# A change to a kernel

A Trainium2 kernel in raw Bass. Each change is traced through the code before it is run; then its result is given, and at the end why.

## The inputs

From the reference program:

~~~python
D_MODEL = 1024
BATCH = 1
SEQ = 512
DEPTH = 2
HEAD_DIM = 64
SWA_HEADS = 6
SWA_WIDTH = SWA_HEADS * HEAD_DIM
DILATED_BRANCHES = ((128, 1), (512, 4), (2048, 16))
SWA_BLOCK = 128
S5_CHANNELS = 256
S5_GROUP = 16
S5_GROUPS = S5_CHANNELS // S5_GROUP
S5_STATE = 64
S5_DT_MIN = 1e-3
S5_DT_MAX = 1e-1
MLA_HEADS = 6
MLA_NOPE = 64
MLA_ROPE = 32
MLA_QK = MLA_NOPE + MLA_ROPE
MLA_V = 64
MLA_WIDTH = MLA_HEADS * MLA_V
MLA_Q_LORA = 256
MLA_KV_LORA = 128
ROPE_THETA = 10000.0
ATTN_BLOCK = 128
D_MIX = SWA_WIDTH + S5_CHANNELS + MLA_WIDTH
IN_SPLITS = (SWA_WIDTH, SWA_WIDTH, SWA_WIDTH, S5_CHANNELS, MLA_Q_LORA, MLA_KV_LORA, MLA_ROPE)
IN_COLS = 3 * SWA_WIDTH + S5_CHANNELS + MLA_Q_LORA + MLA_KV_LORA + MLA_ROPE
T5_BUCKETS = 32
T5_MAX_DISTANCE = 2048
PEER_KEYS = 128
PEER_EXPERTS = PEER_KEYS * PEER_KEYS
PEER_HEADS = 8
PEER_TOPK = 16
PEER_DKEY = 256
PEER_BLOCK = 128
EPS = 1e-6
kernel_name = "hybrid_swa_s5_mla_peer_trunk"
~~~

The reference program's inputs, by name, type and shape:

~~~text
x: float32 [1, 512, 1024]
c: float32 [1, 1024]
w_in: float32 [2, 1024, 1824]
w_out: float32 [2, 1024, 1024]
mix_gain: float32 [2, 1024]
norm1_gain: float32 [2, 1024]
norm2_gain: float32 [2, 1024]
w_ada: float32 [2, 1024, 6144]
b_ada: float32 [2, 6144]
rel_bias: float32 [6, 32]
swa_q_gain: float32 [2, 64]
swa_k_gain: float32 [2, 64]
mla_q_lora_gain: float32 [2, 256]
mla_kv_lora_gain: float32 [2, 128]
w_uq: float32 [2, 256, 576]
w_ukv: float32 [2, 128, 768]
mla_q_gain: float32 [2, 96]
mla_k_gain: float32 [2, 96]
s5_a_re: float32 [2, 16, 64]
s5_a_im: float32 [2, 16, 64]
s5_b_re: float32 [2, 16, 64, 16]
s5_b_im: float32 [2, 16, 64, 16]
s5_c_re: float32 [2, 16, 16, 64]
s5_c_im: float32 [2, 16, 16, 64]
s5_d: float32 [2, 256]
s5_log_dt: float32 [2, 16]
w_glu: float32 [2, 256, 256]
b_glu: float32 [2, 256]
peer_wq: float32 [2, 1024, 2048]
peer_subkeys: float32 [2, 8, 2, 128, 128]
peer_u: float32 [2, 16384, 1024]
peer_v: float32 [2, 16384, 1024]
~~~

## The kernel

This version passes the check below. Parts that the changes do not touch are left out, as marked.

~~~python
import itertools
import math
from contextlib import ExitStack
import numpy as np
import concourse.bass as bass
from concourse import mybir
ALU = mybir.AluOpType
ACT = mybir.ActivationFunctionType
AX = mybir.AxisListType
F32 = mybir.dt.float32
I32 = mybir.dt.int32
U32 = mybir.dt.uint32
P = 128
D = 1024
KD = D // P
S = 512
T = S // P
DEPTH = 2
TILES = DEPTH * T
# ... lines 20 to 23 left out
GROUPS = 16
STATE = 64
GC = 16
SJ = GROUPS * STATE // P
# ... lines 28 to 35 left out
PH = 8
TOPK = 16
SLOTS = PH * TOPK
BATCH = 2
STEEP = 4
STAIR = STEEP * TOPK + (TOPK - STEEP) * STEEP
GROUPS_OF = [(1, 1, 2, 2, 2)] + [(BATCH,) * (PH // BATCH)] * (TILES - 1)
# ... lines 43 to 49 stand in the diff
EPS = 1e-6
BUCKETS = 32
# ... lines 52 to 65 left out
WIDE = 256
# ... lines 67 to 81 left out
    mult = sum(((dist >= 0) & (dist % dil == 0) & (dist <= window)).astype(np.float32)
               for window, dil in BRANCHES)
# ... lines 84 to 106 left out
class Link:
    def __init__(self, eng, own):
        self.eng, self.own, self.count = eng, own, {}
    def mark(self, ins, sem=None):
        sem = sem or self.own
        n = self.count[sem.name] = self.count.get(sem.name, 0) + 1
        ins.then_inc(sem, 1)
        return n
    def __call__(self, ins, sem=None):
        n = self.mark(ins, sem)
        self.eng.wait_ge(sem or self.own, n)
# ... lines 118 to 120 left out
        self.due = next(work, None)
# ... lines 122 to 125 left out
AHEAD = (4, 0, 1, 2, 3)
# ... lines 127 to 133 left out
def clocks():
    start, phase = [-LEAD], [0]
    for j in range(1, TILES + 1):
        start.append(max(phase[j - 1], start[j - 1] + PERIOD))
        phase.append(max(phase[j - 1] + PAIRS, start[j] + READY) if j < TILES else None)
    return start, phase
LEAD = 58
READY = 58
PERIOD = 64
LATE = PH - BATCH
ROUTE_AT, ROUTE_TURN, ROUTE_RATES = 44.5, 56.5, (3.2, 1.9)
HEAD_COSTS, LOT_COSTS = (1.7, 1.7, 3.3), (1.0, 2.2, 3.4)
LATE_AT = (0, 1, 2, 4, 5, 6, 8, 10, 12)
LATE_GATE = 9
START, PHASE = clocks()
CROWDED = 14
def plain_pairs(m):
    return sum(m_ % PAIRS >= CROWDED for m_ in range(m + 1))
def at(j, step):
    return START[j] + step + (2 if step >= 4 else 0)
def early_lots(j):
    return lots_of(j)[:-1] if j + 1 < TILES else lots_of(j)
# ... lines 156 to 184 left out
def build(nc, a, out):
    outer = ExitStack()
    with outer:
        def sem(name):
            return outer.enter_context(nc.semaphore(name))
        top = FLOOR
        def place(name, shape, dt=F32, offset=None):
            nonlocal top
            size = -(-4 * math.prod(shape[1:]) // 32) * 32
            if offset is None:
                offset = top
                top += size
# ... lines 197 to 203 stand in the diff
        HT = place("HT", [P, KD, P])
        YT, SQ5, G5, YB = (place(s, [P, 2, P], offset=aside + 1024 * i) for i, s in enumerate(("YT", "SQ5", "G5", "YB")))
        KTS = place("KTS", [P, 3, S])
        KTM = place("KTM", [QK, HEADS, S])
        VS = place("VS", [P, T, SWA])
# ... lines 209 to 216 left out
        SKT = place("SKT", [P, 2, 2 * P])
# ... lines 218 to 228 left out
        MODC = place("MODC", [P, 2, 2, KD])
# ... lines 230 to 235 left out
        RN = place("RN", [P, 2])
        NMX = place("NMX", [P, 4])
        DEN = place("DEN", [P, 2 * HEADS])
        RDN = place("RDN", [P, 2 * HEADS])
        Y, SQY, TH, G, W = (place(f"v_{s}", [P, (RING + 1) // 2, 2]) for s in ("y", "sq", "th", "g", "w"))
        SU = place("SU", [P, BATCH])
        eye = CPK[:, CP_EYE:CP_EYE + P]
        SEL = CPK[:, CP_SEL:CP_SEL + P]
        ring = [ringbuf[:, b, :] for b in range(RING)]
        ONE = place("ONE", [P, 8])
        base = top
        ZB = [place(f"ZB{i}", [P, 4, P], offset=base + 2048 * i) for i in range(7)]
        PB = place("PB", [P, 2, S], offset=base)
        PT = place("PT", [P, 2, S], offset=base + 4096)
        BM = place("BM", [P, 2, S], offset=base + 8192)
# ... lines 251 to 254 left out
        CT = place("CT", [P, 3, P], offset=base + 18432)
        QM = place("QM", [P, HEADS, QK], offset=base + 19968)
        KC = place("KC", [P, HEADS, QK], offset=base + 22272)
        UT = place("UT", [P, 2, P], offset=base + 24576)
        PRJ = place("PRJ", [P, 1184], offset=base + 25600)
        R7 = place("R7", [P, 7, ROPE], offset=base + 30336)
        HM = place("HM", [P, D], offset=base + 31232)
        KR = place("KR", [P, 1, ROPE], offset=base + 35328)
        BRI = place("BRI", [P, 2, SJ, 32], offset=base + 18432)
        BBS = place("BBS", [P, 2, SJ, 32], offset=base + 20480)
        BT = place("BT", [P, SJ, 32], offset=base + 22528)
        S5P = place("S5P", [P, 3, SJ], offset=base + 35328)
        STP = place("STP", [P, P], offset=base + 35456)
        K5 = place("K5", [P, 14, SJ], offset=base + 35968)
        SC = place("SC", [P, 2 * LATE, KEYS], offset=base)
        T1 = place("T1", [P, 2 * PH, TOPK], offset=base + 8192)
        I1 = place("I1", [P, 2 * PH, TOPK], U32, offset=base + 9216)
        I1f = place("I1f", [P, 2 * PH, TOPK], offset=base + 10240)
        B1 = place("B1", [P, PH, TOPK], offset=base + 11264)
        BC = place("BC", [P, PH, TOPK], U32, offset=base + 11776)
        EQ = place("EQ", [P, LOT, TOPK], offset=base + 12288)
        CA = place("CA", [P, STAIR], offset=base + 16384)
        B2 = place("B2", [P, 2, LOT], U32, offset=base + 17408)
        B2f = place("B2f", [P, 2, LOT], offset=base + 17920)
        EX = place("EX", [P, 2, LOT], offset=base + 18432)
        late_at = base + 24576
        EQL = place("EQL", [P, LOT, TOPK], offset=late_at)
        T1L = place("T1L", [P, 2 * BATCH, TOPK], offset=late_at + 2048)
        I1L = place("I1L", [P, 2 * BATCH, TOPK], U32, offset=late_at + 2304)
        I1fL = place("I1fL", [P, 2 * BATCH, TOPK], offset=late_at + 2560)
        B1L = place("B1L", [P, BATCH, TOPK], offset=late_at + 2816)
        BCL = place("BCL", [P, BATCH, TOPK], U32, offset=late_at + 2944)
        B2L = place("B2L", [P, 2, LOT], U32, offset=late_at + 3072)
        B2fL = place("B2fL", [P, 2, LOT], offset=late_at + 3328)
        EXL = place("EXL", [P, 2, LOT], offset=late_at + 3584)
        CAL = place("CAL", [P, STAIR], offset=late_at + 3840)
        QP = place("QP", [P, 2, WIDE], offset=base + 18944)
        SIDES = place("SIDES", [P, 2, 2, S], offset=base + 18944)
        rows = nc.alloc_sbuf_tensor_at("rows", [BUCKETS + 2, TOEP], F32, offset=FLOOR + 0)
        sel = nc.alloc_sbuf_tensor_at("sel", [BUCKETS + 2, HEADS + 1], F32, offset=FLOOR + 2560)
        wr = nc.alloc_sbuf_tensor_at("wr", [HEADS + 1, TOEP], F32, offset=FLOOR + 3136)
# ... lines 296 to 300 left out
        PS = outer.enter_context(nc.psum_tensor("PS", [P, 8, 512], F32))
        toep = nc.dram_tensor("toep", (HEADS + 1, TOEP), F32, kind="Internal").ap()
        skew = nc.dram_tensor("skew", (HEADS + 1, P, TOEP + 1), F32, kind="Internal").ap()
        xend = nc.dram_tensor("xend", (T, P, D), F32, kind="Internal").ap()
        ahead = nc.dram_tensor("ahead", (len(AHEAD), P, WIDE), F32, kind="Internal").ap()
        dve_step, act_step, route_step, gate_set = sem("dve_step"), sem("act_step"), sem("route_step"), sem("gate_set")
        consts, bias_in, lp_in, s5b_in, gb_in = (sem(s) for s in ("consts", "bias_in", "lp_in", "s5b_in", "gb_in"))
        rel_in, bias_rows, bias_copied, bias_stored, skew_in, exp_c, cbc_in = (
            sem(s) for s in ("rel_in", "bias_rows", "bias_copied", "bias_stored", "skew_in", "exp_c", "cbc_in"))
        w_in = [sem(f"w_in{b}") for b in range(2 + FIRST)]
        sk_in = [sem(f"sk_in{b}") for b in range(2)]
        bm_in = [sem(f"bm_in{b}") for b in range(2)]
        bm0_in = sem("bm0_in")
        ring_in = [sem(f"ring_in{b}") for b in range(RING)]
        w_done = sem("w_done")
        keep_in, keep_done = sem("keep_in"), sem("keep_done")
        ad_dot, ad_ev, ad_mm, ad_out, ad_gain, modc = (
            sem(s) for s in ("ad_dot", "ad_ev", "ad_mm", "ad_out", "ad_gain", "modc"))
        k_act, k_dve, bw_tp, bw_ev, tab_f, tab = (sem(f"s5_{s}") for s in ("k_act", "k_dve", "bw_tp", "bw_ev", "tab_f", "tab"))
# ... lines 320 to 325 stand in the diff
        n1_ss, n1_rs, n1_h, n1_tp, n1_ev = (sem(f"n1_{s}") for s in ("ss", "rs", "h", "tp", "ev"))
        u_ev, bu_mm, rotated, prod, y_mm, s5_y, s5_sq, s5_z, s5_th, s5_g, s5_gate, s5_yb = (
            sem(f"s5_{s}") for s in ("u_ev", "bu_mm", "rotated", "prod", "y_mm", "y", "sq", "z", "th", "g", "gate", "yb"))
        carried = sem("s5_carried")
        yb_tp, yb_ev, wi_ev = sem("yb_tp"), sem("yb_ev"), sem("wi_ev")
        sq_c, sq_q, at_rs, cn, cq_tp, ct_ev, swa_n, swa_tp, swa_ev, sq3, v_ev, prep_used, mla_n, mla_tp, mla_ev = (
            sem(f"at_{s}") for s in ("sq_c", "sq_q", "rs", "cn", "cq_tp", "ct_ev", "swa_n", "swa_tp", "swa_ev", "sq3",
                                     "v_ev", "prep_used", "mla_n", "mla_tp", "mla_ev"))
        lg, lmax, pexp, ptp, pev, omm, at_fin = (sem(f"at_{s}") for s in ("lg", "lmax", "pexp", "ptp", "pev", "omm", "fin"))
        mx_ss, mx_rs, mx_n, mx_tp, mx_ev, wo_res = (sem(f"mx_{s}") for s in ("ss", "rs", "n", "tp", "ev", "res"))
        n2_ss, n2_h, n2_tp, n2_ev = (sem(f"n2_{s}") for s in ("ss", "h", "tp", "ev"))
        q_mm, q_ev, s_ev, s_mm = sem("q_mm"), sem("q_ev"), sem("s_ev"), sem("s_mm")
        g_in, g_exp, idx_done = sem("g_in"), sem("g_exp"), sem("idx_done")
        dotted, squared, gated, diag_in, summed = (sem(f"v_{s}") for s in ("dotted", "squared", "gated", "diag_in", "summed"))
        sides_lo, sides_hi, folded, x_done = (sem(f"f_{s}") for s in ("sides_lo", "sides_hi", "folded", "x_done"))
# ... lines 341 to 348 left out
        slot, turn, before, held = [], [], [], {}
# ... lines 350 to 359 left out
        def ahead_sums(r):
            return (XM, H2)[r % 2][:, 1, :]
# ... lines 362 to 372 stand in the diff
            if c[2] // 4 < 2:
# ... lines 374 to 376 left out
        def ada_kept(eng, m):
            if ada_order[m][2] // 4 == 4:
                eng.wait_ge(ad_gain, gain_count[m])
            else:
                eng.wait_ge(ad_out, out_count[m])
        def sp_program(sp):
# ... lines 383 to 401 left out
            def keep(l):
                if l:
                    sp.wait_ge(keep_done, KEPT * T * l)
# ... lines 405 to 426 left out
            def load_s5(l):
                sp.dma_start(S5P[:, :, :].rearrange("p i j -> p (i j)"), a["p_s5a"][l]).then_inc(s5b_in, 16)
                sp.dma_start(STP[:, :], a["c_steps"]).then_inc(s5b_in, 16)
                sp.dma_start(BRI[:, :, :, :].rearrange("p c j g -> p (c j g)"), a["p_s5b"][l]).then_inc(s5b_in, 16)
                sp.dma_start(CW[:, :, :, :].rearrange("p c j g -> p (c j g)"), a["p_s5c"][l]).then_inc(s5b_in, 16)
            def store_f(k):
                sp.wait_ge(x_done, k + 1)
                dst = xend[k] if k < T else out[0, (k - T) * P:(k - T + 1) * P, :]
                sp.dma_start(dst, HM[:, :]).then_inc(xf_out, 16)
            def load_x(j):
# ... lines 437 to 440 left out
                else:
                    sp.wait_ge(xf_out, 16 * (j - T + 1))
                    src = xend[j - T]
                sp.dma_start(XM[:, j % 2, :], src).then_inc(xm_in, 16)
# ... lines 445 to 458 left out
            load_s5(0)
# ... lines 460 to 466 stand in the diff
            chunk(order[7])
            chunks_ahead(3)
            for q in range(4):
                sp.dma_start(NG[32 * q:32 * q + 32, :],
                             a["norm2_gain"][1, q * WIDE:(q + 1) * WIDE].partition_broadcast(32)).then_inc(ng_in, 16)
# ... lines 472 to 477 left out
            sp.dma_start(bass.AP(skew.tensor, 0, [[TOEP + 1, P], [P * (TOEP + 1), HEADS + 1], [1, TOEP]]),
                         bass.AP(toep.tensor, 0, [[0, P], [TOEP, HEADS + 1], [1, TOEP]])).then_inc(skew_in, 16)
            for j in range(TILES):
                l, t = divmod(j, T)
                mine = order[16:18] if j == 0 else order[number[("wi", j, 0)]:number[("glu", j, 0)] + 1]
                late = order[number[("glu", j, 0)] + 1:number[("wq", j, 0)]]
                for c in mine:
                    if c == ("wi", T, 2):
                        sp.wait_ge(mx_ev, 8 * j)
                        sp.dma_start(LP[:, :], a["p_lp"][l]).then_inc(lp_in, 16)
# ... lines 488 to 494 stand in the diff
                    if c == ("wi", j, 1):
                        load_x(j)
                        if j == T:
# ... lines 498 to 500 left out
                    if c == ("uk", 1, 0):
# ... lines 502 to 508 stand in the diff
                for c in late[:early]:
# ... lines 510 to 580 left out
        def pe_program(pe):
# ... lines 582 to 602 left out
            def ada_dot(c):
# ... lines 604 to 606 left out
                row = 24 * c[1] + c[2]
# ... lines 608 to 627 left out
            def reduce_ahead(r):
# ... lines 629 to 634 left out
                row = 24 + 4 * AHEAD[r]
                for q in range(4):
                    last = pe.matmul(PS[32 * q:32 * q + 32, r % 4, 0:WIDE], ONE[:, 0:1].to_broadcast([P, 32]),
                                     ahead_sums(r)[:, q * WIDE:(q + 1) * WIDE], start=True, stop=(AHEAD[r] < 2), skip_group_check=True)
                if AHEAD[r] >= 2:
                    for q in range(4):
                        last = pe.matmul(PS[32 * q:32 * q + 32, r % 4, 0:WIDE],
# ... lines 642 to 647 stand in the diff
                    for c in range(2):
                        last = pe.transpose(PS[:, 6 + h, c * P:(c + 1) * P],
                                            BBS[:, c, 4 * h:4 * h + 4, :].rearrange("p j g -> p (j g)"), eye)
                    last.then_inc(bw_tp, 1)
            def tile(j):
# ... lines 653 to 656 left out
                pe.wait_ge(q_ev, PH * j) if j else pe.wait_ge(ad_out, 8)
# ... lines 658 to 676 left out
                pe.wait_ge(bw_ev, 2 * (l + 1))
# ... lines 678 to 833 left out
                for k in range(KD):
                    last = pe.transpose(PS[:, 4 + k // 4, k % 4 * P:(k % 4 + 1) * P], HM[:, k * P:(k + 1) * P], eye)
                    if k % 4 == 3:
                        last.then_inc(mx_tp, 1)
                for i in range(4):
                    yield at(j, 35 + i)
                    if i < KEPT:
                        pe.wait_ge(keep_in, 16 * KEPT * (l + 1))
# ... lines 842 to 846 left out
                    if i == 0:
# ... lines 848 to 859 stand in the diff
                if j == T - 1:
                    pe.wait_ge(wo_res, 4 * (j + 1))
                    setup(1)
                pe.wait_ge(n2_h, j + 1)
                for k in range(KD):
                    last = pe.transpose(PS[:, 4 + k // 4, k % 4 * P:(k % 4 + 1) * P],
                                        H2[:, j % 2, k * P:(k + 1) * P], eye)
                    if k % 4 == 3:
                        last.then_inc(n2_tp, 1)
                def score(i):
                    m = PH * j + i
                    pe.wait_ge(q_ev, m + 1)
                    pe.wait_ge(sk_in[m % 2], 16 * (m // 2 + 1))
                    pe.wait_ge(s_ev, m - 1) if i >= 2 else pe.wait_ge(wo_res, 4 * (j + 1))
                    if j == T - 1 and i < 2:
                        pe.wait_ge(bw_ev, 2 * (l + 2))
                    for h in range(2):
                        last = pe.matmul(PS[:, 6 + i % 2, h * P:(h + 1) * P], QP[:, i % 2, h * P:(h + 1) * P],
                                         SKT[:, m % 2, h * P:(h + 1) * P], start=True, stop=True)
                    last.then_inc(s_mm, 1)
                for i in range(PH):
                    yield at(j, 42 + 1.5 * i)
                    m, n = PH * j + i, number[("wq", j, i)]
# ... lines 883 to 892 left out
                    if j == 0 and i == 5:
                        reduce_ahead(4)
                yield at(j, 42 + 1.5 * PH)
                score(PH - 1)
            def background():
                yield at(0, 0)
                pe.wait_ge(bias_in, 16)
                pe.wait_ge(rel_in, 48)
# ... lines 901 to 907 left out
            def pair(k, i):
                m = PAIRS * k + i
                n = 2 * m
                if m == 0:
                    pe.wait_ge(ahead_ev, len(AHEAD) - 1)
                    pe.wait_ge(ahead_gain, 1)
                pe.wait_ge(diag_in, n + 2)
                for c in range(2):
                    if k > 0 and i == 0:
                        pe.wait_ge((sides_lo, sides_hi)[c], k)
                    for q in range(2):
                        row = ring[(n + q) % RING]
                        for r in range(2):
                            half = (r + q) % 2 * HALF
                            mm = pe.matmul(PS[half:half + HALF, 2 * c + r, :],
                                           DIAG[r * HALF:(r + 1) * HALF, (n + q) % DIAGS, :],
                                           row[r * HALF:(r + 1) * HALF, D + c * 512:D + (c + 1) * 512],
                                           start=(i == 0), stop=(i == PAIRS - 1), skip_group_check=True)
                        if c == 1:
                            mm.then_inc(summed, 1)
            def fold_sides(k):
                pe.wait_ge(s_ev, PH * min(k + 2, TILES))
                for c in range(2):
                    pe.wait_ge((sides_lo, sides_hi)[c], k + 1)
                    for r in range(2):
                        last = pe.matmul(PS[r * HALF:(r + 1) * HALF, 6 + c, :], fold[:, :], SIDES[:, c, r, :],
# ... lines 934 to 945 left out
        def act_program(act):
            link = Link(act, act_step)
            def first_columns():
                for i in range(9):
                    if i < 8:
# ... lines 951 to 953 left out
                        act.activation(ADP[:, :], PS[:, 4 + 2 * (i % 2), 0:WIDE], ACT.Copy).then_inc(ad_ev, 1)
                    if i >= 1:
                        act.wait_ge(ad_mm, i)
                        r, at_ = divmod(i - 1, 4)
                        act.activation(MODC[:, 0, r, 2 * at_:2 * at_ + 2], PS[:, 5 + 2 * ((i - 1) % 2), 0:4:2],
                                       ACT.Copy).then_inc(ad_out, 1)
                    yield
            def ada_take(c):
# ... lines 962 to 964 left out
                act.activation(ADP[:, :], PS[:, 6, WIDE:2 * WIDE], ACT.Copy).then_inc(ad_ev, 1)
            def ada_keep(c, bank):
                m, l, r, at_ = ada_number[c], c[1], c[2] // 4, c[2] % 4
                if r == 4:
                    return
                act.wait_ge(ad_mm, m + 1)
# ... lines 971 to 979 stand in the diff
                act.activation(dt, S5P[:, 2, :], ACT.Exp).then_inc(k_act, 1)
                yield "rates"
                act.wait_ge(k_dve, 3 * l + 1)
                act.activation(MAG[:, l, :], tmp, ACT.Exp).then_inc(k_act, 1)
                act.wait_ge(k_dve, 3 * l + 2)
                act.activation(sn, w, ACT.Sin, scale=TWO_PI).then_inc(k_act, 1)
                act.activation(s2, w, ACT.Sin, scale=TWO_PI / 2).then_inc(k_act, 1)
                yield "turns"
                act.wait_ge(tab_f, l + 1)
                link(act.activation(CS[:, :, :], SN[:, :, :], ACT.Sin, scale=TWO_PI / 2))
                yield "half"
                act.activation(SN[:, :, :], SN[:, :, :], ACT.Sin, scale=TWO_PI).then_inc(tab, 1)
                yield "sine"
                link(act.activation(CS[:, :, :], CS[:, :, :], ACT.Square, scale=math.sqrt(2.0)))
                yield "square"
                act.activation(CS[:, :, :], CS[:, :, :], ACT.Copy, scale=-1.0, bias=1.0).then_inc(tab, 1)
            def keep_ahead(r):
                if r == 0:
                    act.wait_ge(ahead_gain, 1)
                else:
# ... lines 1000 to 1002 left out
                    act.activation(STG[:, r % 2, :], PS[:, r % 4, 0:WIDE], ACT.Copy).then_inc(ahead_ev, 1)
                    act.wait_ge(ahead_ev, r)
                act.dma_start(ahead[r], STG[:, r % 2, :]).then_inc(ahead_out[r % 2], 16)
            def gates(j, g):
                act.wait_ge(g_in, lots_before(j) + g + 1)
                h0, h1 = lots_of(j)[g]
                gate = GATE[:, j % 2, TOPK * h0:TOPK * h1]
                act.activation(gate, gate, ACT.Exp).then_inc(g_exp, 1)
            def bw_evac(l):
                for h in range(2):
                    act.wait_ge(bw_tp, 2 * l + h + 1)
                    act.activation(BW[:, :, h, :], PS[:, 6 + h, 0:2 * P], ACT.Copy).then_inc(bw_ev, 1)
# ... lines 1015 to 1040 left out
            def tile(j):
# ... lines 1042 to 1061 left out
                for i in range(1, 8):
# ... lines 1063 to 1065 left out
                    if i == 1:
                        dst = PRJ[:, 768:1024]
                    elif i == 2:
                        dst = PRJ[:, 1024:1184]
                    elif i < 6:
                        dst = PRJ[:, (i - 3) * WIDE:(i - 2) * WIDE]
                    else:
                        dst = VS[:, t, (i - 6) * 192:(i - 5) * 192]
# ... lines 1074 to 1134 left out
                def evac(i):
# ... lines 1136 to 1138 left out
                        act.wait_ge(omm, m - 1)
                    act.activation(PT[:, i % 2, 0:width], PS[:, 6, 0:width], ACT.Copy).then_inc(pev, 1)
                tables = setup(1) if j == T - 1 else None
                for i in range(2 * HEADS + 2):
                    yield at(j, 19 + i)
                    if tables and i in (4, 8):
                        next(tables, None)
                    if i < 2 * HEADS:
                        act.wait_ge(lmax, 12 * j + i + 1)
                        act.activation(PB[:, i % 2, 0:width], PB[:, i % 2, 0:width], ACT.Exp, scale=-1.0,
                                       bias=NMX[:, i % 4:i % 4 + 1], accum_out=DEN[:, i:i + 1]).then_inc(pexp, 1)
# ... lines 1150 to 1164 left out
                for c, lo, hi in ((0, 0, SWA), (1, SWA, SWA + S5C), (2, SWA + S5C, D)):
                    act.wait_ge(at_fin, 2 * j + (1, 1, 2)[c])
                    act.activation(SQ[:, lo:hi], HM[:, lo:hi], ACT.Square, accum_out=V0[:, c:c + 1]).then_inc(mx_ss, 1)
                yield at(j, 33)
                act.wait_ge(mx_rs, j + 1)
                for c, lo, hi in ((0, 0, SWA), (1, SWA, SWA + S5C), (2, SWA + S5C, D)):
                    act.activation(HM[:, lo:hi], HM[:, lo:hi], ACT.Copy, scale=RS[:, c:c + 1]).then_inc(mx_n, 1)
                yield at(j, 34)
                for k in range(KD):
                    if k % 4 == 0:
# ... lines 1175 to 1180 stand in the diff
                yield at(j, 41)
                if j == 0:
                    keep_ahead(3)
                if tables:
                    bw_evac(1)
                for b in range(2):
                    act.wait_ge(n2_tp, 2 * j + b + 1)
                    act.activation(HT[:, 4 * b:4 * b + 4, :].rearrange("p k n -> p (k n)"), PS[:, 4 + b, :],
                                   ACT.Copy).then_inc(n2_ev, 1)
                def score_ev(i):
                    act.wait_ge(s_mm, PH * j + i + 1)
                    dst = SC[:, 2 * i:2 * i + 2, :].rearrange("p h n -> p (h n)") if i < LATE else SKT[:, i % 2, :]
                    act.activation(dst, PS[:, 6 + i % 2, 0:WIDE], ACT.Copy).then_inc(s_ev, 1)
                due = [(b, g) for g, b in enumerate(gate_clock(j)[:-1])]
                for i in range(PH + 1):
# ... lines 1196 to 1201 left out
                    if i < PH:
                        act.wait_ge(w_done, number[("wq", j, i)] + 1)
                        if i >= 2:
                            act.wait_ge(s_mm, PH * j + i - 1)
                        act.activation(QP[:, i % 2, :], PS[:, 4 + i % 2, 0:WIDE], ACT.Copy).then_inc(q_ev, 1)
                    if i >= 1:
                        score_ev(i - 1)
                    if j == 0 and i == 6:
                        keep_ahead(4)
                    if tables and i % 2:
                        next(tables, None)
                for b, g in due:
                    yield b
                    gates(j, g)
            def background():
                yield at(0, 0)
                act.wait_ge(consts, 64)
                act.activation(ccol[:, 1, :], ccol[:, 0, :], ACT.Exp, scale=-1.0).then_inc(exp_c, 1)
                first8 = first_columns()
                next(first8)
                head(0, 0)
                next(tables0)
# ... lines 1224 to 1283 left out
        def dve_program(dve):
# ... lines 1285 to 1297 left out
            def once():
# ... lines 1299 to 1303 left out
                dve.tensor_copy(CBC[:, :, :], ccol[:, 0, :].unsqueeze(2).to_broadcast([P, KD, 32])).then_inc(cbc_in, 1)
# ... lines 1305 to 1312 left out
            def column_scale(l):
                if l == 0:
                    dve.wait_ge(ad_out, ada_done(0, 1))
                else:
                    dve.wait_ge(modc_in, 16 * 2 * KD)
                link(dve.tensor_tensor(MODC[:, l, :, :], MODC[:, l, :, :], G1C[:, l, 0:2, :], ALU.add))
                dve.scalar_tensor_tensor(MODC[:, l, 1, :], MODC[:, l, 1, :], 1.0, G1C[:, l, 2, :],
# ... lines 1320 to 1329 stand in the diff
                link(dve.tensor_scalar(LQ[:, 0:1], LP[:, LP_SQ:LP_SQ + 1], -HD ** -0.5, None, ALU.mult))
                link(dve.tensor_scalar(LQ[:, 1:2], LP[:, LP_MQ:LP_MQ + 1], -QK ** -0.5, None, ALU.mult))
                link(dve.tensor_scalar(LQ[:, 2:4], LP[:, LP_BG:LP_BG + 2], 0.5, None, ALU.mult))
            def setup(l):
# ... lines 1334 to 1422 left out
            def tile(j):
# ... lines 1424 to 1549 left out
                tables = setup(1) if j == T - 1 else None
                late = lot(j - 1, len(lots_of(j - 1)) - 1) if j else iter(())
                next(late, None)
                for i in range(2 * HEADS + 1):
# ... lines 1554 to 1561 left out
                    if i == 2:
                        dve.wait_ge(s5_gate, j + 1)
                        dve.wait_ge(s5_g, j + 1)
                        dve.scalar_tensor_tensor(YB[:, :, :], SQ5[:, :, :], 1.0, G5[:, :, :], ALU.add, ALU.mult)\
                            .then_inc(s5_yb, 1)
                    if tables and i in (7, 9, 11):
                        next(tables, None)
                    m = 12 * j + i
                    b = 7 * (j - 1) + min(i, HEADS)
                    dve.wait_ge(lg, m + 1)
                    if j == 0:
# ... lines 1573 to 1604 left out
                for i in range(4):
                    yield at(j, 36 + i)
                    cols = slice(i * WIDE, (i + 1) * WIDE)
                    if i < KEPT:
                        dve.wait_ge(keep_done, KEPT * j + i + 1)
# ... lines 1610 to 1619 stand in the diff
                        next(tables, None)
                yield at(j, 40)
                for _ in tables or ():
                    pass
                h2 = H2[:, j % 2, :]
# ... lines 1625 to 1637 stand in the diff
                nonlocal routed
                routed += 1
                ins.then_inc(route_step, 1)
            def top16(values, tops, places):
                for half in range(2):
                    part = slice(8 * half, 8 * half + 8)
# ... lines 1644 to 1650 left out
            def lot(j, g):
# ... lines 1652 to 1655 left out
                if h0 >= LATE and j + 1 < TILES:
                    t1, i1, i1f, b1, bc2, eq, ca, b2, b2f, ex = T1L, I1L, I1fL, B1L, BCL, EQL, CAL, B2L, B2fL, EXL
                    mine, both = slice(0, nh), slice(0, 2 * nh)
                else:
                    t1, i1, i1f, b1, bc2, eq, ca, b2, b2f, ex = T1, I1, I1f, B1, BC, EQ, CA, B2, B2f, EX
                    mine, both = slice(h0, h1), slice(2 * h0, 2 * h1)
                for h in range(h0, h1):
                    o = mine.start + h - h0
                    for side in range(2):
                        yield
                        if side == 0:
                            dve.wait_ge(s_ev, PH * j + h + 1)
# ... lines 1668 to 1747 left out
            def pair(k, i):
# ... lines 1749 to 1752 left out
                for q in range(2):
                    n = 2 * m + q
                    dve.wait_ge(ring_in[n % RING], 16 * (n // RING + 1))
                    row = ring[n % RING][:, 0:D]
# ... lines 1757 to 1762 left out
            def finish(k):
                dve.wait_ge(folded, k + 1)
                if k >= 1:
# ... lines 1766 to 1772 stand in the diff
            feed = Feed(background())
            feed.upto(-1)
            for k in range(TILES):
# ... lines 1776 to 1782 left out
        with nc.Block() as block:
            @block.sync
            def _(sp):
                sp_program(sp)
            @block.gpsimd
            def _(pool):
                pool_program(pool)
            @block.tensor
            def _(pe):
                pe_program(pe)
            @block.scalar
            def _(act):
                act_program(act)
            @block.vector
            def _(dve):
                dve_program(dve)
def kernel(**inputs):
# ... lines 1800 to 1823 left out
    def cols(w, n):
# ... lines 1825 to 1863 left out
~~~

## The check

Each version is built for the chip and then run in the instruction-level simulator with its race detector on. The run must end, and the outputs must be finite and agree with the reference within bounds. A version can fail by a data race, a semaphore race, a deadlock, NaN or inf, wrong values, a read of memory that it has not written, or a refusal by the build. The simulator fills memory that was never written with NaN and refuses most reads of bytes that still belong to an earlier tile.

## Change 1, to the kernel above

~~~diff
--- before.py
+++ after.py
@@ -43,7 +43,7 @@
 LOT = BATCH * TOPK
 PAIRS = SLOTS // 2
 RING = 8
-KEPT = 2
+KEPT = 3
 FIRST = 4
 DIAGS = 4
 HALF = P // 2
@@ -197,7 +197,8 @@
             assert offset + size <= CEILING, (name, offset, size)
             return nc.alloc_sbuf_tensor_at(name, shape, dt, offset=offset)
         ringbuf = place("ringbuf", [P, RING, 2 * D])
-        MOD = place("MOD", [P, 4, D])
+        MOD = place("MOD", [P, D])
+        ROWS = place("ROWS", [P, 3, WIDE])
         XM = place("XM", [P, 2, D])
         H2 = place("H2", [P, 2, D])
         aside = top
@@ -320,6 +321,7 @@
         ahead_in = [sem(f"ahead_in{b}") for b in range(AHEAD_SLOTS)]
         ahead_step, ahead_acc, ahead_mm, ahead_ev, ahead_gain, ng_in, one_set = (
             sem(f"ah_{s}") for s in ("step", "acc", "mm", "ev", "gain", "ng_in", "one_set"))
+        rows_mm, g1_ev = sem("rows_mm"), sem("g1_ev")
         ahead_out = [sem(f"ahead_out{b}") for b in range(2)]
         modc_in, mod_in = sem("modc_in"), sem("mod_in")
         xm_in, xf_out = sem("xm_in"), sem("xf_out")
@@ -362,11 +364,8 @@
         def ahead_stored(eng):
             for b in range(2):
                 eng.wait_ge(ahead_out[b], 16 * len(AHEAD[b::2]))
-        def ahead_row(r, k=None):
-            at_ = AHEAD.index(r) * P * WIDE
-            if k is None:
-                return bass.AP(ahead.tensor, at_, [[0, P], [32 * WIDE, 4], [1, WIDE]])
-            return bass.AP(ahead.tensor, at_ + 32 * WIDE * (k // 2) + P * (k % 2), [[1, P], [1, 1]])
+        def ahead_column(r, k):
+            return bass.AP(ahead.tensor, AHEAD.index(r) * P * WIDE + 32 * WIDE * (k // 2) + P * (k % 2), [[1, P], [1, 1]])
         def ada_done(l, r):
             return out_count[ada_number[("ada", l, 4 * r + 3)]]
         def ada_dotted(eng, c):
@@ -460,7 +459,9 @@
             for i in range(2, 6):
                 chunk(order[i])
             sp.dma_start(LP[:, :], a["p_lp"][0]).then_inc(lp_in, 16)
-            sp.dma_start(MOD[:, 1, :], a["norm2_gain"][0, :].partition_broadcast(P)).then_inc(gb_in, 16)
+            for q in range(4):
+                sp.dma_start(ROWS[32 * q:32 * q + 32, 1, :],
+                             a["norm2_gain"][0, q * WIDE:(q + 1) * WIDE].partition_broadcast(32)).then_inc(gb_in, 16)
             sp.wait_ge(bias_copied, 2)
             sp.dma_start(toep, wr[:, :]).then_inc(bias_stored, 16)
             chunk(order[6])
@@ -488,7 +489,7 @@
                         sp.wait_ge(wo_res, 4 * j)
                         sp.wait_ge(n2_h, j)
                         for i, r in enumerate((2, 4, 3)):
-                            sp.dma_start(MOD[:, i, :].rearrange("p (q c) -> p q c", q=4), ahead_row(r)).then_inc(mod_in, 16)
+                            sp.dma_start(ROWS[:, i, :], ahead[AHEAD.index(r)]).then_inc(mod_in, 16)
                     chunk(c)
                     if c == ("wi", 1, 1):
                         sp.wait_ge(ahead_mm, len(AHEAD))
@@ -502,7 +503,7 @@
                         ahead_stored(sp)
                         for i in range(2):
                             for k in range(KD):
-                                sp.dma_start(MODC[:, 1, i, k:k + 1], ahead_row(i, k),
+                                sp.dma_start(MODC[:, 1, i, k:k + 1], ahead_column(i, k),
                                              allow_slow_non_contiguous=True).then_inc(modc_in, 16)
                 n = (t + 1) * P
                 early = FIRST if j == 0 else 0
@@ -642,6 +643,8 @@
                                          eye[0:ADA_ROWS, row + q:row + q + 1].to_broadcast([ADA_ROWS, 32]),
                                          ADB[:, :], start=False, stop=True, skip_group_check=True)
                 last.then_inc(ahead_mm, 1)
+            def spread(i, q, dst):
+                return pe.matmul(dst, eye[:, 32 * q:32 * q + 1].to_broadcast([P, P]), ROWS[:, i, :], start=True, stop=True)
             def setup(l):
                 pe.wait_ge(k_dve, 3 * (l + 1))
                 for h in range(2):
@@ -848,12 +851,25 @@
                         pe.wait_ge(bw_ev, 2 * (l + 1))
                         pe.wait_ge(mx_ev, KD * (j + 1))
                         pe.wait_ge(at_fin, 2 * (j + 1))
+                        pe.wait_ge(ad_out, ada_done(0, 2)) if l == 0 else pe.wait_ge(mod_in, 48)
+                        for q in range(4):
+                            last = spread(0, q, PS[:, 4 + q // 2, q % 2 * WIDE:(q % 2 + 1) * WIDE])
+                        last.then_inc(rows_mm, 1)
                     if i >= 2:
                         pe.wait_ge(wo_res, 4 * j + i - 1)
                     for k in range(KD):
                         last = pe.matmul(PS[:, 6 + i % 2, 0:WIDE], HT[:, k, :], wt[:, k * WIDE:(k + 1) * WIDE],
                                          start=(k == 0), stop=(k == KD - 1))
                     last.then_inc(used, 1)
+                yield at(j, 40)
+                pe.wait_ge(wo_res, 4 * (j + 1))
+                if j == 0:
+                    pe.wait_ge(ad_gain, 4)
+                    pe.wait_ge(ad_out, ada_done(0, 3))
+                for i in (1, 2):
+                    for q in range(4):
+                        last = spread(i, q, PS[:, 2 + 2 * i + q // 2, q % 2 * WIDE:(q % 2 + 1) * WIDE])
+                last.then_inc(rows_mm, 1)
                 yield at(j, 41)
                 if j == 0:
                     reduce_ahead(3)
@@ -971,9 +987,12 @@
                 if r < 2:
                     act.activation(MODC[:, l, r, 2 * at_:2 * at_ + 2], PS[:, bank, WIDE:WIDE + 4:2],
                                    ACT.Copy).then_inc(ad_out, 1)
+                elif r < 4:
+                    mine = slice(32 * at_, 32 * at_ + 32)
+                    act.activation(ROWS[mine, 2 * r - 4, :], PS[mine, bank, WIDE:2 * WIDE], ACT.Copy).then_inc(ad_out, 1)
                 else:
-                    act.activation(MOD[:, (2, 4, 3, 5).index(r), at_ * WIDE:(at_ + 1) * WIDE],
-                                   PS[:, bank, WIDE:2 * WIDE], ACT.Copy).then_inc(ad_out, 1)
+                    act.activation(MOD[:, at_ * WIDE:(at_ + 1) * WIDE], PS[:, bank, WIDE:2 * WIDE],
+                                   ACT.Copy).then_inc(ad_out, 1)
             def setup(l):
                 dt, tmp, w, sn, s2 = (K5[:, i, :] for i in range(5))
                 act.wait_ge(s5b_in, 64 * (l + 1))
@@ -1175,6 +1194,9 @@
                         act.wait_ge(mx_tp, 2 * j + k // 4 + 1)
                     act.activation(HT[:, k, :], PS[:, 4 + k // 4, k % 4 * P:(k % 4 + 1) * P], ACT.Copy,
                                    scale=LP[:, LP_MIX + k:LP_MIX + k + 1]).then_inc(mx_ev, 1)
+                yield at(j, 35)
+                act.wait_ge(rows_mm, 2 * j + 1)
+                act.activation(HM[:, :].rearrange("p (b c) -> p b c", b=2), PS[:, 4:6, :], ACT.Copy).then_inc(g1_ev, 1)
                 yield at(j, 39)
                 act.wait_ge(wo_res, 4 * (j + 1))
                 act.activation(SQ[:, :], XM[:, j % 2, :], ACT.Square, accum_out=VN[:, 1:2]).then_inc(n2_ss, 1)
@@ -1320,10 +1342,11 @@
                                          ALU.add, ALU.mult).then_inc(modc, 1)
             def row_gain(c, bank):
                 m, l, at_ = ada_number[c], c[1], c[2] % 4
-                row = MOD[:, 1, at_ * WIDE:(at_ + 1) * WIDE]
-                dve.wait_ge(gb_in, 16)
+                mine = slice(32 * at_, 32 * at_ + 32)
+                row = ROWS[mine, 1, :]
+                dve.wait_ge(gb_in, 64)
                 dve.wait_ge(ad_mm, m + 1)
-                link(dve.scalar_tensor_tensor(row, PS[:, bank, WIDE:2 * WIDE], 1.0, row, ALU.add, ALU.mult), ad_gain)
+                link(dve.scalar_tensor_tensor(row, PS[mine, bank, WIDE:2 * WIDE], 1.0, row, ALU.add, ALU.mult), ad_gain)
             def columns(j):
                 l = j // T
                 dve.wait_ge(lp_in, 16 * (l + 1))
@@ -1610,10 +1633,9 @@
                     else:
                         dve.wait_ge(w_done, number[("wo", j, i)] + 1)
                     if i == 0:
-                        dve.wait_ge(ad_out, ada_done(0, 2)) if l == 0 else dve.wait_ge(mod_in, 48)
-                        dve.wait_ge(mx_tp, 2 * (j + 1))
+                        dve.wait_ge(g1_ev, j + 1)
                     res = HM[:, cols]
-                    link(dve.tensor_tensor(res, PS[:, 6 + i % 2, 0:WIDE], MOD[:, 0, cols], ALU.mult))
+                    link(dve.tensor_tensor(res, PS[:, 6 + i % 2, 0:WIDE], res, ALU.mult))
                     dve.tensor_tensor(XM[:, j % 2, cols], XM[:, j % 2, cols], res, ALU.add).then_inc(wo_res, 1)
                     add_ahead(j, (2, 2, 1, 0)[i])
                     if tables:
@@ -1625,13 +1647,14 @@
                 dve.wait_ge(n2_ss, j + 1)
                 link(dve.tensor_scalar(VN[:, 1:2], VN[:, 1:2], 1.0 / D, EPS, ALU.mult, ALU.add))
                 link(rsqrt(VN[:, 1:2], RN[:, 1:2], 1))
-                if l == 0:
-                    dve.wait_ge(ad_out, ada_done(0, 3))
+                dve.wait_ge(rows_mm, 2 * (j + 1))
                 dve.wait_ge(wo_res, 4 * (j + 1))
                 if j == 1:
                     dve.wait_ge(ahead_mm, len(AHEAD))
-                link(dve.scalar_tensor_tensor(h2, XM[:, j % 2, :], RN[:, 1:2], MOD[:, 1, :], ALU.mult, ALU.mult))
-                dve.tensor_tensor(h2, h2, MOD[:, 2, :], ALU.add).then_inc(n2_h, 1)
+                halves = h2.rearrange("p (b c) -> p b c", b=2)
+                link(dve.scalar_tensor_tensor(halves, XM[:, j % 2, :].rearrange("p (b c) -> p b c", b=2), RN[:, 1:2],
+                                              PS[:, 4:6, :], ALU.mult, ALU.mult))
+                dve.tensor_tensor(halves, halves, PS[:, 6:8, :], ALU.add).then_inc(n2_h, 1)
                 add_ahead(j, 2 * KD)
                 yield from route(j)
             def step(ins):
@@ -1766,7 +1789,7 @@
                     dve.wait_ge(xf_out, 16 * k)
                 dve.wait_ge(ad_out, ada_done(k // T, 5))
                 sums = PS[:, 6:8, :]
-                link(dve.tensor_tensor(sums, sums, MOD[:, 3, :].rearrange("p (b c) -> p b c", b=2), ALU.mult))
+                link(dve.tensor_tensor(sums, sums, MOD[:, :].rearrange("p (b c) -> p b c", b=2), ALU.mult))
                 dve.tensor_tensor(HM[:, :].rearrange("p (b c) -> p b c", b=2),
                                   XM[:, k % 2, :].rearrange("p (b c) -> p b c", b=2), sums, ALU.add).then_inc(x_done, 1)
             ahead_sum = sum_ahead()
~~~

### Trace

1. The diff in order.
- `KEPT` goes 2 to 3. It scales the `keep_in` and `keep_done` counts.
- `MOD` shrinks to `[P, D]`; new `ROWS` is `[P, 3, WIDE]`.
- New semaphores are `rows_mm` and `g1_ev`.
- `ahead_row` becomes `ahead_column`.
- SP: the layer 0 gain load becomes four DMAs on `gb_in`; layer 1 loads `ROWS[:, i, :]` from `ahead`.
- PE: `spread` is new. Four matmuls go to banks 4-5 before the `wo` matmuls. At step 40, eight go to banks 4-5 and 6-7.
- ACT: `ada_keep` writes `ROWS` or `MOD`; a new copy takes banks 4-5 to `HM`.
- DVE: `row_gain` works on a quadrant; the residual multiplies by `HM`; norm2 reads banks 4-5 and 6-7; `finish` reads the smaller `MOD`.

2. Space. `MOD` falls from 4*1024*4 = 16384 to 4096 bytes per partition, and `ROWS` adds 3072, so 9216 bytes are freed. The buffer that `KEPT` enlarges is among the left-out lines. A chunk is `KD*WIDE*4` = 8192 bytes, as the slice `wt[:, k * WIDE:(k + 1) * WIDE]` shows. On that size one more kept chunk leaves 1024 bytes spare.

3. Does `spread` select the right row? The stationary operand is column 32q of `eye`, broadcast to `[P, P]`, and the moving operand is `ROWS[:, i, :]`, `[P, 256]`. Each output partition gets the sum of `eye[k, 32q] * ROWS[k, i, n]`, which is `ROWS[32q, i, n]`. For q = 0..3, `PS[:, 4 + q // 2, q % 2 * WIDE...]` fills 4 low, 4 high, 5 low and 5 high, each inside one bank. Zero times NaN would spoil the sum, so all 128 partitions must be written. `ada_keep` with `at_` 0..3 writes partitions 0-31 to 96-127 of rows 0 (r = 2) and 2 (r = 3). Row 1 comes from four 32-partition DMAs, and `row_gain` then scales each quarter. All rows are covered.

4. Layer 1 rows. The SP loop `(2, 4, 3)` puts r = 2, 4, 3 into rows 0, 1, 2, matching `2 * r - 4` and the gain row. `ahead[AHEAD.index(r)]` is `[P, WIDE]` with quarter q at partitions 32q onward, as `reduce_ahead` writes it. Could this load overwrite rows that PE is still reading for tile 3? SP waits for `n2_h` at 4; that increment follows the DVE wait for `rows_mm` at 8, which is the last spread of tile 3. The reuse is ordered.

5. Counts. Four DMAs give `gb_in` 64, and `row_gain` waits for 64. `rows_mm` rises by two per tile: ACT waits for 2j+1 and DVE for 2j+2. For tiles 0, 3 and 7 these are 1/2, 7/8 and 15/16. `g1_ev` rises by one per tile and DVE waits for j+1. One engine increments each of these two semaphores, so their counts have one meaning.

6. First spread, banks 4-5. The mix transposes of `HM` used these banks. PE waits for `mx_ev` at `KD * (j + 1)`, so all eight ACT copies have left them. `ad_out` at `ada_done(0, 2)` covers layer 0 row 0; `mod_in` 48 covers layer 1. PE already needed that value indirectly through `wo_res` at i = 2, but now needs it at i = 0. The placement of PE's ada work is in left-out lines, so an earlier hang cannot be established from the print.

7. The `HM` reuse. ACT writes `HM` after `rows_mm` 2j+1. Those matmuls follow PE's transposes that read `HM`, and ACT also waited for both `mx_tp` counts. DVE waits for `g1_ev` before its in-place multiply, and the add is behind `link`. The removed `mx_tp` wait is therefore covered by this chain.

8. Step 40, entry side. PE waits for `wo_res` at 4(j+1). DVE has then read banks 6 and 7 for all four residual pieces, and ACT's read of banks 4-5 precedes `g1_ev`, hence `wo_res`. For j = 0, `ad_gain` 4 and `ada_done(0, 3)` cover rows 1 and 2. Writing banks 4-7 is ordered against earlier readers. The pair matmuls use `2 * c + r`, banks 0-3, and `reduce_ahead(3)` uses bank 3.

9. Step 40, exit side: who may write banks 6-7 before DVE has read them? The reader is `dve.tensor_tensor(halves, halves, PS[:, 6:8, :], ALU.add).then_inc(n2_h, 1)`. PE normally stops at `pe.wait_ge(n2_h, j + 1)` before its norm2 transposes. One branch comes before that wait:
`if j == T - 1: pe.wait_ge(wo_res, 4 * (j + 1)); setup(1)`.
PE `setup(1)` waits for `k_dve` at 6, then transposes `BBS` into `PS[:, 6 + h, c * P:(c + 1) * P]`, which is columns 0-255 of bank 6 and of bank 7.

10. Tile 3 by hand.
- PE passes `wo_res` 16, writes the four gain quarters to banks 4-5 and the four shift quarters to banks 6-7, and raises `rows_mm` to 8.
- The repeated `wo_res` 16 wait is already met, so in this branch only `k_dve` 6 stands before the transposes.
- DVE at `yield at(j, 40)` runs `for _ in tables or (): pass`, which finishes its `setup(1)` generator before it touches norm2.
- It then waits for `n2_ss`, computes the reciprocal root, waits for `rows_mm` 8, does the multiply from banks 4-5, and only then reads banks 6-7.

11. Could the `k_dve` wait hide the overlap? `k_dve` is the setup generator's semaphore, and ACT's setup also waits for `3 * l + 1` and `3 * l + 2`. The generator's interior is left out, but it is drained before the norm2 lines, so its count of 6 cannot stand for the later add. `n2_h` 4 is the increment that follows that read, and PE waits for it only after `setup(1)`. DVE's `rows_mm` wait orders the spread before the read, yet says nothing about the later transposes.

12. The same banks have a second exposure. ACT's `bw_evac(1)` reads `PS[:, 6 + h, 0:2 * P]` after `bw_tp`, with no wait for `n2_h`, while DVE reads banks 6-7. The Trainium skill's PSUM page says any two different engines on one bank and quadrant at once collide, two readers included. Before the change the shift row was in SBUF and DVE's norm2 touched no PSUM, so the early `setup(1)` was harmless.

13. Forecast. Rows, counts and entry waits hold. The fault is at tile 3: PE's table transposes rewrite the low halves of banks 6 and 7 with nothing placing them after DVE's shift read. The missing order exists on every schedule, even when timing favours the reader. Shift values may also be lost, but the race detector should report the unordered access first.

Verdict before the run: it fails with a data race (chance of passing: 4 in 100).

### Result

The version failed with a data race.

~~~text
PsumBankConflict: PSUM bank conflict (core 0): DVE READ(PS) and the earlier PE WRITE(PS) both use PSUM bank 6, partitions 0-31, and nothing orders them: the earlier instruction is PE instruction #3300 and engine DVE is only synchronized with PE instructions through #3290.
Prior Instruction I-9210 :  PE Matmult out=[dt.float32@PS_set+3200:[[4096, 128], [1, 128]]] in=[dt.float32@CPK_72_set:[[440, 128], [1, 128]], dt.float32@BBS_122_set+256:[[512, 128], [1, 128]]] start_tensor_calc=True stop_tensor_calc=True is_transpose=True tile_size=(128, 128) tile_position=(0, 0)  update:S[s5_bw_tp]++1
Current Instruction I-28087 : DVE TensorTensor wait:S[dve_step]>=559 out=[dt.float32@H2_53_set+1024:[[2048, 128], [1, 1024]]] in=[dt.float32@H2_53_set+1024:[[2048, 128], [1, 1024]], dt.float32@PS_set+3072:[[4096, 128], [1, 1024]]] op=AluOpType.add  update:S[n2_h]++1
~~~

## Trying a fix

Steps 9 to 11 found this fault: I-9210 is a `setup(1)` transpose of `BBS` into bank 6, I-28087 the shift add reading it. PE #3300 lies beyond #3290, the last that DVE knows. The transposes must follow `n2_h` 4; `bw_tp` then orders step 12's reader.

~~~diff
--- before.py
+++ after.py
@@ -874,8 +874,7 @@
                 if j == 0:
                     reduce_ahead(3)
+                pe.wait_ge(n2_h, j + 1)
                 if j == T - 1:
-                    pe.wait_ge(wo_res, 4 * (j + 1))
                     setup(1)
-                pe.wait_ge(n2_h, j + 1)
                 for k in range(KD):
                     last = pe.transpose(PS[:, 4 + k // 4, k % 4 * P:(k % 4 + 1) * P],
~~~

The add that raises `n2_h` is the last norm2 read of banks 4 to 7, so the table transposes now follow it, and `bw_evac(1)` follows them through `bw_tp`. The old `wo_res` wait is implied. The risk is a deadlock if the left-out DVE setup waits for `bw_ev`, since it is drained before norm2; that is unlikely. Layer 1, with its reloaded `ROWS` and third kept chunk, may still hide a second fault. Chance of passing: 83 in 100.

The patched version passed the check.

The run confirms the order: with the transposes behind `n2_h`, the check passes, though nothing was run on a chip. The patch cures the fault. It gives up the overlap of the table transposes with norm2's DVE work, and keeps the whole change. The feared deadlock, which rested on DVE's left-out setup lines, did not occur, nor did a second fault in layer 1. The check names no other place.

## Why change 1 failed

Any two accesses by different engines to one PSUM bank and quadrant must be ordered by a wait or a chain of waits, two reads included; the Trainium skill's PSUM page gives the rule. `rows_mm` orders the spread before DVE's read, but not a later PE write after it. Before the change the shift row lay in SBUF, so these lines needed no such wait.

A chip would be exposed to harm. The transposes can replace shift values in columns 0-255 and 512-767, and simultaneous access can raise an error and return wrong data.

The trace in hindsight. The forecast was right, and steps 9 to 11 decided it.

Step 2 took the kept-chunk size from a slice because the placement is left out; the build accepted the placement. Step 11 leaned on a generator whose interior is left out. Step 6 left open whether PE's earlier `ad_out` wait could hang; the patched version runs to the end with that wait in place, so it does not hang there.

Step 12 named a second exposure, ACT's early `bw_evac(1)` against the DVE read. No message names it. The patched version lacks it without moving the evacuation: `bw_evac(1)` waits for `bw_tp`, and the transposes that raise it now follow `n2_h`.

To carry over. When a change moves an operand from SBUF into PSUM banks, list every writer and reader of those banks on the other engines, including branches taken on one tile only, and find the wait or chain of waits that places each before the operand is written or after its last read. A wait on the producer's semaphore does not protect the read from the next writer.
